# A change to a kernel

A Trainium2 kernel in Tile for eight cores. Each change is traced through the code before it is run; then its result is given, and at the end why.

## The inputs

From the reference program:

~~~python
D_MODEL = 1024
BATCH = 1
SEQ = 1024
DEPTH = 1
HEAD_DIM = 64
DA_HEADS = 8
DA_V_DIM = 2 * HEAD_DIM
NSA_HEADS = 16
NSA_GROUPS = 2
NSA_HPG = NSA_HEADS // NSA_GROUPS
CMP_BLOCK = 32
CMP_STRIDE = 16
CMP_HIDDEN = 256
SLC_BLOCK = 64
SLC_TOPN = 16
WIN = 512
Q_BLOCK = 128
SLC_Q_BLOCK = 64
D_FF = 2816
ROPE_THETA = 10000.0
EPS = 1e-6
NEG_INF = -1e30
FORCE_SCORE = 1e9
DA_QK_W = DA_HEADS * 2 * HEAD_DIM
DA_V_W = DA_HEADS * DA_V_DIM
NSA_Q_W = NSA_HEADS * HEAD_DIM
NSA_KV_W = NSA_GROUPS * HEAD_DIM
NSA_GATE_W = 3 * NSA_HEADS
IN_WIDTHS = (DA_QK_W, DA_QK_W, DA_V_W, NSA_Q_W) + (NSA_KV_W,) * 6 + (NSA_GATE_W, D_MODEL, D_MODEL)
D_IN = sum(IN_WIDTHS)
kernel_name = 'hybrid_diffattn_nsa_macaron'
_drawn_inputs = setup_float32
def setup_float32(seed: int = 0) -> dict:
    key = jax.random.key(0)
    ks = jax.random.split(key, 24)
    f32 = jnp.float32
    def w(k, shape, fan_in):
        return jax.random.normal(k, shape, f32) * fan_in ** -0.5
    def gain(k, shape):
        return 1.0 + 0.05 * jax.random.normal(k, shape, f32)
    return {
        'x': jax.random.normal(ks[0], (BATCH, SEQ, D_MODEL), f32),
        'ffn1_norm': gain(ks[1], (DEPTH, D_MODEL)),
        'ffn1_w1': w(ks[2], (DEPTH, D_MODEL, D_FF), D_MODEL),
        'ffn1_w3': w(ks[3], (DEPTH, D_MODEL, D_FF), D_MODEL),
        'ffn1_w2': w(ks[4], (DEPTH, D_FF, D_MODEL), D_FF),
        'mix_norm': gain(ks[5], (DEPTH, D_MODEL)),
        'w_in': w(ks[6], (DEPTH, D_MODEL, D_IN), D_MODEL),
        'da_lambda': 0.1 * jax.random.normal(ks[7], (DEPTH, 4, HEAD_DIM), f32),
        'da_head_norm': gain(ks[8], (DEPTH, DA_HEADS, DA_V_DIM)),
        'cmp_pos': 0.1 * jax.random.normal(ks[9], (DEPTH, 2, CMP_BLOCK, HEAD_DIM), f32),
        'cmp_w1': w(ks[10], (DEPTH, 2, CMP_BLOCK * HEAD_DIM, CMP_HIDDEN), CMP_BLOCK * HEAD_DIM),
        'cmp_w2': w(ks[11], (DEPTH, 2, CMP_HIDDEN, HEAD_DIM), CMP_HIDDEN),
        'w_proj_da': w(ks[12], (DEPTH, DA_V_W, D_MODEL), DA_V_W),
        'w_proj_nsa': w(ks[13], (DEPTH, NSA_Q_W, D_MODEL), NSA_Q_W),
        'w_out': w(ks[14], (DEPTH, D_MODEL, D_MODEL), D_MODEL),
        'ffn2_norm': gain(ks[15], (DEPTH, D_MODEL)),
        'ffn2_w1': w(ks[16], (DEPTH, D_MODEL, D_FF), D_MODEL),
        'ffn2_w3': w(ks[17], (DEPTH, D_MODEL, D_FF), D_MODEL),
        'ffn2_w2': w(ks[18], (DEPTH, D_FF, D_MODEL), D_FF),
        'final_norm': gain(ks[19], (D_MODEL,)),
    }
def setup_float32(seed=0):
    import zlib
    import numpy as np
    out = dict(_drawn_inputs(seed))
    spreads = {}
    factors = {'da_head_norm': 3.021, 'cmp_pos': 3.813, 'ffn2_norm': 3.138}
    for name, (base, spread) in spreads.items():
        noise = np.random.default_rng([zlib.crc32(name.encode()), seed]).standard_normal(out[name].shape)
        drawn = base * np.exp(spread * noise) if base else spread * noise
        out[name] = __import__('jax').numpy.asarray(drawn.astype(out[name].dtype))
    for name, factor in factors.items():
        out[name] = (out[name] * factor).astype(out[name].dtype)
    return out
def setup_inputs():
    return {k: jnp.asarray(v).astype(jnp.bfloat16) for k, v in setup_float32(0).items()}
~~~

## The kernel

This version passes the check below. Parts that the changes do not touch are left out, as marked.

~~~python
import numpy as np
import ml_dtypes
from concourse import mybir
import concourse.bass as bass
from concourse import masks
from concourse.libnrt import PhysicalAddress, get_dma_mask_from_physical, logical_to_physical_core_id
from concourse.kernels.custom_comms.mesh import tile_mesh_alltoall_device, tile_mesh_allgather_device
AF = mybir.ActivationFunctionType
AX = mybir.AxisListType
OP = mybir.AluOpType
BF = mybir.dt.bfloat16
F32 = mybir.dt.float32
G = [list(range(8))]
EPS = 1e-6
LIMIT = int(np.float32(560.0).view(np.int32))
def input_shard_spec():
    return {
        "x": (None, ("core_a", "core_b"), None),
        "ffn1_w1": (None, None, "hbm"),
        "ffn1_w3": (None, None, "hbm"),
        "ffn1_w2": (None, "hbm", None),
        "ffn2_w1": (None, None, "hbm"),
        "ffn2_w3": (None, None, "hbm"),
        "ffn2_w2": (None, "hbm", None),
        "da_head_norm": (None, ("core_a", "core_b", "hbm"), None),
    }
def peer(arm, rank):
    lg = arm.logical - arm.logical % 8 + rank
    ph = logical_to_physical_core_id(lg % 128, arm.node_id_4 & 1, trn_type="TRN2")
    return ph, PhysicalAddress.from_phys(ph)
def rope_table():
    i = (np.arange(128) % 32).astype(np.float32)
    inv = (1.0 / (np.float32(10000.0) ** (i * 2.0 / 64.0))).astype(np.float32)
    ang = np.arange(1024, dtype=np.float32)[None, :] * inv[:, None]
    return np.stack([np.cos(ang), np.sin(ang)], axis=1).astype(ml_dtypes.bfloat16)
def kernel(tc, ins, outs):
    nc = tc.nc
    with tc.sbuf_pool(name="c", bufs=1) as cp, tc.sbuf_pool(name="w", bufs=15) as wp, \
            tc.sbuf_pool(name="t", bufs=2) as tp, tc.sbuf_pool(name="p", bufs=8) as ptp, \
            tc.psum_pool(name="big", bufs=2) as pbig, tc.psum_pool(name="o", bufs=2) as po, \
            tc.psum_pool(name="m", bufs=2) as pm:
        with tc.manual_schedule(engines={mybir.EngineType.PE, mybir.EngineType.Activation, mybir.EngineType.DVE}):
            body(tc, nc, ins, outs, cp, wp, tp, ptp, pbig, po, pm)
def body(tc, nc, ins, outs, cp, wp, tp, ptp, pbig, po, pm):
    pid = nc.partition_id()
    ndep = mybir.DependencyInfo(mybir.DependencyClass.NoSync, mybir.DependencyReason.DATA)
    sdep = mybir.DependencyInfo(mybir.DependencyClass.Sync, mybir.DependencyReason.DATA)
    cs_d = nc.inline_tensor(rope_table())
    wz = cp.tile([128, 512], BF, name="wz")
    nc.vector.memset(wz[:], 0.0)
    warm = cp.tile([128, 2], F32, name="warm")
    nc.vector.memset(warm[:], 0.0)
    def keep_warm(n):
        ps = po.tile([128, 512], F32, name="o")
        for _ in range(n):
            nc.tensor.matmul(ps[:], lhsT=wz[:, 0:128], rhs=wz[:], start=True, stop=True)
    keep_warm(7)
    growr = cp.tile([128, 4096], BF, name="growr", tag="sdb")
    hgr = cp.tile([1, 128], BF, name="hgr")
# ... lines 60 to 63 left out
    xo = cp.tile([128, 1024], BF, name="xo", tag="xo")
    xt = cp.tile([128, 1024], BF, name="xt", tag="xt")
    half = (pid % 2) * 128
    nc.sync.dma_start(out=xo[:], in_=ins["x"][0, bass.ds(half, 128), :])
    nc.sync.dma_start(out=xt[:], in_=ins["x"][0, bass.ds(128 - half, 128), :])
    nc.scalar.activation(warm[:], warm[:], AF.Silu)
    ident_t = cp.tile([128, 128], BF, name="ident")
    masks.make_identity(nc, ident_t[:])
    ident = ident_t[:]
    ones = cp.tile([1, 128], BF, name="ones")
    nc.gpsimd.memset(ones[:], 1.0)
    mhalf = cp.tile([128, 8], F32, name="mhalf")
    nc.gpsimd.memset(mhalf[:], -0.5)
    dmas = []
    def stream_dma(out, in_):
        d = nc.sync.dma_start(out=out, in_=in_)
        if len(dmas) >= 3:
            tc.add_manual_dep(d.ins, dmas[-3].ins.name, sdep, reason="keep the DMA queue short")
        dmas.append(d)
        return d
    gates_dma = {}
    def wload(shape, src):
        n = int(np.prod(shape))
        t = wp.tile([128, 2048], BF, name="w")
        v = t[:, 0:n]
        if len(shape) == 2:
            v = v.rearrange("p (a b) -> p a b", a=shape[0])
        stream_dma(v, src)
        return v
# ... lines 93 to 115 left out
    grow = [cp.tile([128, 1024], BF, name=f"grow{i}") for i in range(4)]
    def gain_mm(i, n, out):
        nc.tensor.matmul(out, lhsT=ones[:], rhs=growr[0:1, i * 1024 + n * 512:i * 1024 + (n + 1) * 512], start=True, stop=True)
    for n in range(2):
        ps = pm.tile([128, 512], F32, name="m")
        gain_mm(0, n, ps[:])
        (nc.vector.tensor_copy if n else nc.scalar.copy)(grow[0][:, n * 512:(n + 1) * 512], ps[:])
    def v4(ap):
        return ap.rearrange("p (a b) -> p a b", a=4)
    class Norm:
        def __init__(self, g):
            self.g = g
            self.r = None
            self.ss = [tp.tile([128, 1], F32, name=f"ss{n}") for n in range(2)]
            self.xg = [tp.tile([128, 512], BF, name=f"xg{n}") for n in range(2)]
        def square(self, n, src, dve=False):
            junk = tp.tile([128, 512], BF, name=f"junk{int(dve)}", bufs=1)
            if dve:
                nc.vector.scalar_tensor_tensor(out=junk[:], in0=src, scalar=1.0, in1=src, op0=OP.mult, op1=OP.mult, accum_out=self.ss[n][:])
            else:
                nc.scalar.activation(junk[:], src, AF.Square, accum_out=self.ss[n][:])
        def scale(self, n, src):
            nc.vector.tensor_tensor(self.xg[n][:], src, self.g[:, n * 512:(n + 1) * 512], op=OP.mult)
        def sumsq(self):
            r = tp.tile([128, 1], F32, name="rs")
            nc.vector.tensor_scalar(r[:], self.ss[0][:], self.ss[1][:], 1024 * EPS, op0=OP.add, op1=OP.add)
            return r
        def prep(self):
            self.r = self.sumsq()
            nc.gpsimd.tensor_tensor(self.r[:], self.r[:], mhalf[:, 0:1], op=OP.pow)
        def finish(self, dst):
            if self.r is None:
                self.prep()
            r = self.r
            dg = tp.tile([128, 128], BF, name="dg")
            self.dg = nc.vector.tensor_scalar(dg[:], ident, r[:], 32.0, op0=OP.mult, op1=OP.mult)
            for n in range(2):
                ps = pm.tile([128, 512], F32, name="m")
                for c in range(4):
                    nc.tensor.matmul(ps[:, c * 128:(c + 1) * 128], lhsT=self.xg[n][:, c * 128:(c + 1) * 128], rhs=dg[:], start=True, stop=True)
                if n == 0:
                    self.last = nc.scalar.copy(dst[n][:], v4(ps[:]))
                else:
                    nc.vector.tensor_copy(dst[n][:], v4(ps[:]))
    def hpair(nm, **kw):
        return [cp.tile([128, 4, 128], BF, name=f"{nm}{n}", **({"tag": f"{kw['tag']}{n}"} if kw else {})) for n in range(2)]
    def join(own, oth):
        h = [cp.tile([128, 4, 256], BF, name=f"hj{n}", tag=f"hj{n}") for n in range(2)]
        for n in range(2):
            nc.vector.tensor_copy(h[n][:, :, 0:128], own[n][:])
        for n in range(2):
            nc.vector.tensor_copy(h[n][:, :, 128:256], oth[n][:])
        return h
    def pair_send(rxs, srcs, stream):
        with tc.collective(replica_groups=G, shared_outs=[a[:] for a in rxs], sems=1, stream=stream) as cc:
            for arm in tc.SwitchCoreId([mybir.EngineType.Pool], n=256):
                ph, pa = peer(arm, (arm.logical % 8) ^ 1)
                for rx, src in zip(rxs, srcs):
                    cc.remote_dma(rx[:], src[:], remote_sem=cc.sems[0], pid=pa.pnc, routing_id=pa.rid,
                                  dma_engine_mask=get_dma_mask_from_physical(arm.pa.phys, ph))
            cc.wait_inc(cc.sems[0], 16 * len(rxs), acquire=[a[:] for a in rxs])
    def ffn(hown, hoth, W, xin, xs, stream, consume, mid=None):
        l1, l2 = W
        gs = [ptp.tile([128, 2, 512], BF, name="pt") for _ in range(6)]
        g = [gs[f // 2][:, f % 2, 0:256] for f in range(11)]
        early = []
        for f in range(2):
            ps = pm.tile([128, 512], F32, name="m")
            early.append(ps)
            for w in range(2):
                for kd in range(8):
                    nc.tensor.matmul(ps[:, w * 256:w * 256 + 128], lhsT=l1[f][w][kd], rhs=hown[kd // 4][:, kd % 4, :], start=(kd == 0), stop=(kd == 7))
        hT = join(hown, hoth)
        for f in range(11):
            if f < 2:
                ps = early[f]
                for w in range(2):
                    for kd in range(8):
                        nc.tensor.matmul(ps[:, w * 256 + 128:w * 256 + 256], lhsT=l1[f][w][kd], rhs=hoth[kd // 4][:, kd % 4, :], start=(kd == 0), stop=(kd == 7))
            else:
                ps = pm.tile([128, 512], F32, name="m")
                for w in range(2):
                    for kd in range(8):
                        nc.tensor.matmul(ps[:, w * 256:w * 256 + 256], lhsT=l1[f][w][kd], rhs=hT[kd // 4][:, kd % 4, :], start=(kd == 0), stop=(kd == 7))
            s = tp.tile([128, 256], BF, name="sil")
            self_last[0] = nc.scalar.activation(s[:], ps[:, 0:256], AF.Silu)
            nc.vector.tensor_tensor(g[f], s[:], ps[:, 256:512], op=OP.mult)
        if mid is not None:
            mid()
        part = [cp.tile([128, 512], BF, name=f"part{n}", tag=f"part{n}") for n in range(2)]
        recv = [cp.tile([128, 512], BF, name=f"recv{stream}{n}") for n in range(2)]
        for hf in range(2):
            off = 128 if hf == 0 else 0
            for n in range(2):
                sl = slice(n * 512, (n + 1) * 512)
                ps = pm.tile([128, 512], F32, name="m") if hf == 0 else pbig.tile([128, 1024], F32, name="big")
                for f in range(11):
                    nc.tensor.matmul(ps[:, 0:512], lhsT=g[f][:, off:off + 128], rhs=l2[f][:, sl], start=(f == 0), stop=(f == 10))
                if hf == 0:
                    (nc.vector.tensor_copy if n == 0 else nc.scalar.copy)(part[n][:], ps[:, 0:512])
                else:
                    nc.vector.scalar_tensor_tensor(out=xs[n][:], in0=ps[:, 0:512], scalar=0.5, in1=xs[n][:], op0=OP.mult, op1=OP.add)
                    consume(n)
            if hf == 0:
                pair_send(recv, part, stream)
                for n in range(2):
                    nc.vector.scalar_tensor_tensor(out=xs[n][:], in0=recv[n][:], scalar=0.5, in1=xin[n], op0=OP.mult, op1=OP.add)
    self_last = [None, None]
    keep_warm(7)
# ... lines 225 to 227 left out
    for i, xx in enumerate((xo, xt)):
        for n in range(2):
            nms[i].square(n, xx[:, n * 512:(n + 1) * 512], dve=(n == 1))
        for n in range(2):
            nms[i].scale(n, xx[:, n * 512:(n + 1) * 512])
# ... lines 233 to 235 left out
    def gain_row(i, after):
        for n in range(2):
            ps = po.tile([128, 512], F32, name="o")
            gain_mm(i, n, ps[:])
            ev = nc.scalar.copy(grow[i][:, n * 512:(n + 1) * 512], ps[:])
            tc.add_manual_dep(ev.ins, after.ins.name, ndep, reason="off the critical path")
    gain_row(1, nms[1].last)
    mats = cp.tile([128, 2560], BF, name="mats")
    def mat(i):
        return mats[:, i * 128:(i + 1) * 128]
    m0 = nc.gpsimd.memset(mats[:, 128:1280], 0.0)
    tc.add_manual_dep(m0.ins, nms[1].dg.ins.name, sdep, reason="GpSimd free for the first norms")
    id3 = ident.rearrange("p (c d) -> p c d", c=2)
    m3 = [mat(i).rearrange("p (c d) -> p c d", c=2) for i in range(10)]
    nc.gpsimd.tensor_scalar(m3[1][:, :, 0:32], id3[:, :, 32:64], -1.0, None, op0=OP.mult)
    nc.gpsimd.tensor_copy(m3[1][:, :, 32:64], id3[:, :, 0:32])
    for g in range(2):
        for e in range(2):
            nc.gpsimd.tensor_copy(m3[2 + g][:, e, :], id3[:, g, :])
            nc.gpsimd.tensor_scalar(m3[4 + g][:, e, 0:32], id3[:, g, 32:64], -1.0, None, op0=OP.mult)
            nc.gpsimd.tensor_copy(m3[4 + g][:, e, 32:64], id3[:, g, 0:32])
            nc.gpsimd.tensor_copy(m3[6 + 2 * g + e][:, e, :], id3[:, g, :])
    tri, far, cmask = mat(10), mat(11), mats[:, 1536:2560]
    m1 = nc.gpsimd.memset(mats[:, 1280:2560], 1.0)
    tc.add_manual_dep(m1.ins, nms[1].dg.ins.name, sdep, reason="GpSimd free for the first norms")
    nc.gpsimd.affine_select(out=tri, in_=tri, pattern=[[1, 128]], compare_op=OP.is_ge, fill=0.0, base=0, channel_multiplier=-1)
    nc.gpsimd.affine_select(out=far, in_=far, pattern=[[-1, 128]], compare_op=OP.is_gt, fill=0.0, base=0, channel_multiplier=1)
    for e in range(2):
        sl = slice(64 * e, 64 * e + 64)
        nc.gpsimd.affine_select(out=cmask[sl], in_=cmask[sl], pattern=[[1, 1024]], compare_op=OP.is_ge, fill=0.0, base=-31, channel_multiplier=-16)
    cs = cp.tile([128, 2, 128], BF, name="cs")
    nc.scalar.dma_start(out=cs[:], in_=cs_d[:, :, bass.ds(pid * 128, 128)])
    pos = cp.tile([32, 128], BF, name="pos")
    nc.scalar.dma_start(out=pos[:], in_=ins["cmp_pos"][0].rearrange("s (i r) d -> (s i) (r d)", r=2))
    cw2 = cp.tile([128, 2, 2, 128], BF, name="cw2")
# ... lines 271 to 274 left out
    lamb = cp.tile([128, 4, 64], BF, name="lamb")
    nc.scalar.dma_start(out=lamb[:], in_=ins["da_lambda"][0].unsqueeze(0).to_broadcast([128, 4, 64]))
    xs = [cp.tile([128, 512], F32, name=f"x1{n}") for n in range(2)]
    nmx = Norm(grow[1])
    def mix_half(n):
        nmx.square(n, xs[n][:])
        nmx.scale(n, xs[n][:])
    ffn(hpr[0], hpr[1], W1, [xo[:, 0:512], xo[:, 512:1024]], xs, "s0", mix_half)
    hT = hpair("hm")
    hgp = pm.tile([128, 512], F32, name="m")
    nc.tensor.matmul(hgp[:, 0:1], lhsT=hgr[:], rhs=ones[0:1, 0:1], start=True, stop=True)
    hg = cp.tile([128, 1], F32, name="hg")
# ... lines 287 to 289 left out
    lt = cp.tile([128, 2, 64], F32, name="lt")
    l4 = lamb[:].rearrange("p (a b) d -> p a b d", b=2)
    nc.vector.tensor_tensor(lt[:], l4[:, :, 0, :], l4[:, :, 1, :], op=OP.mult)
    lsum = cp.tile([128, 2], F32, name="lsum")
    nc.vector.reduce_sum(lsum[:], lt[:], axis=AX.X)
    lexp = cp.tile([128, 2], F32, name="lexp")
    ex = nc.scalar.activation(lexp[:], lsum[:], AF.Exp)
    tc.add_manual_dep(ex.ins, nmx.last.ins.name, ndep, reason="table switch off the critical path")
    nlam = cp.tile([128, 1], F32, name="nlam")
# ... lines 299 to 301 left out
    def load_cols(c0, c1):
        return [(c, min(256, c1 - c), wload([8, min(256, c1 - c)], w_in[:, :, c:c + min(256, c1 - c)])) for c in range(c0, c1, 256)]
# ... lines 304 to 308 left out
    sda = cp.tile([128, 4096], BF, name="sda", tag="sda")[:][:, 0:2048].rearrange("p (a b) -> p a b", a=8)
    rxa = cp.tile([128, 8, 256], BF, name="rxa")
    sdb = cp.tile([128, 8, 512], BF, name="sdb", tag="sdb")
    rxb = cp.tile([128, 8, 512], BF, name="rxb")
    sd2 = cp.tile([128, 8, 400], BF, name="sd2")
    rx2 = cp.tile([128, 8, 400], BF, name="rx2")
    for o in (128, 194, 260):
        nc.gpsimd.memset(sd2[:, :, o:o + 2], 1.0)
    nc.gpsimd.memset(sd2[:, :, 396:400], 0.0)
    Cb = cs[:, 0, :].unsqueeze(1).to_broadcast([128, 4, 128])
    Sb = cs[:, 1, :].unsqueeze(1).to_broadcast([128, 4, 128])
    def colw(W, c, n):
        for c0, m, v in W:
            if c0 <= c and c + n <= c0 + m:
                return v[:, :, c - c0:c - c0 + n]
        raise AssertionError
    def projT(W, cols):
        ps = pm.tile([128, 512], F32, name="m")
        for i, c in enumerate(cols):
            w = colw(W, c, 128)
            for kd in range(8):
                nc.tensor.matmul(ps[:, i * 128:(i + 1) * 128], lhsT=w[:, kd, :], rhs=hT[kd // 4][:, kd % 4, :], start=(kd == 0), stop=(kd == 7))
        return ps
    ps = projT(Wsm, (4096, 4224, 4352, 4608))
    sm = tp.tile([128, 4, 128], BF, name="smr", bufs=1)
    nc.scalar.copy(sm[:], v4(ps[:]))
    ps = pm.tile([128, 512], F32, name="m")
# ... lines 336 to 345 left out
    ps = pm.tile([128, 512], F32, name="m")
# ... lines 347 to 356 left out
    rot = po.tile([128, 512], F32, name="o")
    nc.tensor.matmul(rot[:, 0:256], lhsT=mat(1), rhs=sm[:, 2:4, :], start=True, stop=True)
    Cb2, Sb2 = (cs[:, i, :].unsqueeze(1).to_broadcast([128, 2, 128]) for i in range(2))
    kt = [tp.tile([128, 2, 128], BF, name=f"kt{i}", tag=f"t{i + 1}") for i in range(2)]
# ... lines 361 to 363 left out
    pvs = [pbig.tile([128, 1024], F32, name="big") for _ in range(2)]
# ... lines 365 to 368 left out
    kk = po.tile([128, 512], F32, name="o")
# ... lines 370 to 376 left out
    nc.scalar.copy(sd2[:, 4:8, 0:128], v4(pvs[1][:, 0:512]))
    tile_mesh_alltoall_device(tc, rx2[:], sd2[:], replica_groups=G, stream="a2")
    ready = []
    jobs = [(W, base, sd, off, b) for (W, base, sd, off) in ((Wqda, 0, sda, 0), (Wkda, 1024, sda, 128), (Wqns, 3072, sdb, 0)) for b in range(2)]
    def rope_in(job):
        W, base, sd, off, b = job
        ps = projT(W, [base + (4 * b + i) * 128 for i in range(4)])
        if base == 3072:
            raw = sdb[:, 4 * b:4 * b + 4, 128:256]
        else:
            rawt = tp.tile([128, 512], BF, name="raw", tag="raw")
            raw = v4(rawt[:])
        nc.scalar.copy(raw, v4(ps[:]))
        return raw
    def rope_out(job, raw):
        W, base, sd, off, b = job
        t1 = tp.tile([128, 512], BF, name="t1", tag="t1")
        t2 = tp.tile([128, 512], BF, name="t2", tag="t2")
        rot = po.tile([128, 512], F32, name="o")
        nc.tensor.matmul(rot[:, 0:512], lhsT=mat(1), rhs=raw, start=True, stop=True)
        nc.vector.tensor_tensor(v4(t1[:]), raw, Cb, op=OP.mult)
        nc.vector.tensor_tensor(v4(t2[:]), v4(rot[:, 0:512]), Sb, op=OP.mult)
        self_last[1] = nc.vector.tensor_tensor(sd[:, 4 * b:4 * b + 4, off:off + 128], v4(t1[:]), v4(t2[:]), op=OP.add)
        ready.append(self_last[1])
        if base == 1024 and b == 1:
            tile_mesh_alltoall_device(tc, rxa[:], sda, replica_groups=G, stream="a1")
    posT = cp.tile([128, 32], BF, name="posT")
    ug = cp.tile([128, 4, 64], F32, name="ug")
    nc.gpsimd.memset(ug[:], 0.0)
    gel = cp.tile([128, 4, 2, 64], BF, name="gel")
    kcBD = cp.tile([128, 128], BF, name="kcBD")
    kcs = [[cp.tile([128, 512], BF, name=f"kcs{s}", tag=f"part{s}"), tp.tile([128, 512], BF, name=f"kcu{s}", tag=f"t{s + 1}")] for s in range(2)]
    u2 = cp.tile([128, 4, 64], F32, name="u2")
    cpt = [cp.tile([128, 512], BF, name=f"cpt{n}") for n in range(2)]
    vcBD = cp.tile([128, 2, 65], BF, name="vcBD")
    gt = cp.tile([128, 8, 6], F32, name="gt")
    nc.gpsimd.memset(kcBD[:], 0.0)
    nc.gpsimd.memset(vcBD[:], 0.0)
    for e in range(2):
        nc.gpsimd.memset(vcBD[64 * e:64 * e + 64, e, 64:65], 1.0)
    def cmp_pos_t():
        pps = pm.tile([128, 1024], BF, name="m")
        nc.tensor.transpose(pps[:, 0:32], pos[:], ident[0:32, 0:32])
        nc.vector.tensor_copy(posT[:], pps[:, 0:32])
    def cmp_in():
        nc.scalar.activation(gt[:], rx2[:, :, 390:396], AF.Tanh, scale=0.5)
        nc.vector.tensor_scalar(gt[:], gt[:], 0.5, 0.5, op0=OP.mult, op1=OP.add)
        for s in range(2):
            for a in range(2):
                p = posT[:, s * 16 + 8 * a:s * 16 + 8 * a + 8].unsqueeze(1).unsqueeze(1).to_broadcast([128, 8, 8, 8])
                nc.vector.tensor_tensor(kcs[s][a][:].rearrange("p (a b i) -> p a b i", a=8, b=8),
                                        rx2[:, :, 262 + 64 * s:326 + 64 * s].rearrange("p a (b i) -> p a b i", b=8), p, op=OP.add)
# ... lines 429 to 439 left out
    rope_out(jobs[5], raws[5])
    tile_mesh_alltoall_device(tc, rxb[:], sdb[:], replica_groups=G, stream="a4")
    cw1 = ins["cmp_w1"][0].rearrange("s (i p) h -> s p i h", p=128)
    n0 = len(dmas)
    Wc1 = [[wload([8, 256], cw1[s][:, 8 * a:8 * a + 8, :]) for a in range(2)] for s in range(2)]
    tc.add_manual_dep(dmas[n0 + 3].ins, ready[3].ins.name, sdep, reason="exchange first")
    Wga = load_cols(4912, 5936)
    Wgb = load_cols(5936, 6960)
    def load_rows(nm):
        src = ins[nm][0].rearrange("(n p) d -> p n d", p=128)
        r = []
        for c in range(0, 8, 2):
            a = wload([2, 1024], src[:, c:c + 2, :])
            r += [a[:, 0, :], a[:, 1, :]]
        return r
# ... lines 455 to 461 left out
    def cmp_hidden(s):
        if s == 0:
            hid.append(pm.tile([128, 512], F32, name="m"))
        hp = hid[0]
        for c in range(2):
            for i in range(16):
                nc.tensor.matmul(hp[:, (2 * s + c) * 64:(2 * s + c) * 64 + 63], lhsT=Wc1[s][i // 8][:, i % 8, c * 128:(c + 1) * 128],
                                 rhs=kcs[s][i // 8][:, i:i + 8 * 62 + 1:8], start=(i == 0), stop=(i == 15))
    def cmp_poly():
        nc.vector.tensor_copy(ug[:, :, 0:63], hid[0][:, 0:256].rearrange("p (a b) -> p a b", a=4)[:, :, 0:63])
        nc.vector.scalar_tensor_tensor(out=u2[:], in0=ug[:], scalar=0.044715, in1=ug[:], op0=OP.mult, op1=OP.mult)
        nc.vector.scalar_tensor_tensor(out=u2[:], in0=u2[:], scalar=1.0, in1=ug[:], op0=OP.add, op1=OP.mult)
    def cmp_gelu():
        nc.scalar.activation(u2[:], u2[:], AF.Tanh, scale=0.7978845608028654)
        for e in range(2):
            nc.vector.scalar_tensor_tensor(out=gel[:, :, e, :], in0=u2[:], scalar=1.0, in1=ug[:], op0=OP.add, op1=OP.mult)
    def cmp_kv():
        kb = pm.tile([128, 512], F32, name="m")
        for c in range(2):
            nc.tensor.matmul(kb[:, 0:64], lhsT=cw2[:, 0, c, :], rhs=gel[:, c, 0, :], start=(c == 0), stop=(c == 1))
        for c in range(2):
            nc.tensor.matmul(kb[:, 64:128], lhsT=gel[:, 2 + c, :, :].rearrange("p e n -> p (e n)"), rhs=cw2[:, 1, c, 0:64], start=(c == 0), stop=(c == 1))
        return lambda: cmp_kv_out(kb)
    def cmp_kv_out(kb):
        for e in range(2):
            sl = slice(64 * e, 64 * e + 64)
            nc.vector.tensor_scalar(kcBD[sl, sl], kb[sl, 0:64], 0.5, None, op0=OP.mult)
            nc.vector.tensor_scalar(vcBD[sl, e, 0:64], kb[sl, 64:128], 0.5, None, op0=OP.mult)
    def cmp_scores(hf):
        ps = pm.tile([128, 512], F32, name="m")
        for s in range(4):
            nc.tensor.matmul(ps[:, s * 128:(s + 1) * 128], lhsT=kcBD[:], rhs=rxb[:, 4 * hf + s, 128:256], start=True, stop=True)
        sl = slice(hf * 512, (hf + 1) * 512)
        nc.scalar.activation(cpt[hf][:], ps[:], AF.Exp, scale=0.125)
        return lambda: nc.vector.tensor_tensor(cpt[hf][:], cpt[hf][:], cmask[:, sl], op=OP.mult)
    sy = [cp.tile([128, 8, 128], BF, name=f"sy{w}") for w in range(2)]
    ry = [cp.tile([128, 8, 128], BF, name=f"ry{w}") for w in range(2)]
    def blocks(qb, window):
        T = 2 * qb
        lst = []
        for a in range(0, T, 2):
            if window and a < T - 4:
                continue
            if window and a == T - 4:
                lst.append(([(a + 1, 0, 256, 0), (a, 0, 128, 256)], "far"))
            else:
                lst.append(([(a, 0, 256, 0), (a + 1, 0, 256, 256)], None))
        lst.append(([(T, 0, 256, 0), (T + 1, 128, 128, 256)], "diag"))
        return lst
    class Group:
        def __init__(self, kind, qb):
# ... lines 513 to 515 left out
            self.units = []
            parts = [(rxa, 0, 128, 0, 129, 0, False)] if kind == "da" else \
                [(rxb, 0, 256, 130, 65, 130, False), (rxb, 0, 384, 196, 65, 260, True)]
            for pi, p in enumerate(parts):
# ... lines 520 to 527 left out
        def start(self):
            self.O = [po.tile([128, 512], F32, name="o") for _ in range(2)]
        def cmp(self):
            if self.kind == "ns":
                for i in range(2):
                    t = 2 * self.qb + i
                    mm = nc.tensor.matmul(self.O[i][:, 0:130], lhsT=cpt[t // 4][:, (t % 4) * 128:(t % 4 + 1) * 128],
                                          rhs=vcBD[:].rearrange("p a b -> p (a b)"), start=False, stop=False)
                    tc.add_manual_dep(mm.ins, self.first[i].ins.name, ndep, reason="bank start first")
                    self.lasts.setdefault(i, []).append(mm)
        def scores(self, u):
            (rx, qo, ko, _, _, _, _), pairs, mk, _, _ = u
            ps = pbig.tile([128, 2, 512], F32, name="big")
# ... lines 541 to 549 left out
            pt = ptp.tile([128, 2, 512], BF, name="pt")
            nc.scalar.activation(pt[:, :, 0:wd], ps[:, :, 0:wd], AF.Exp, scale=0.125)
            return pt
        def mask(self, u, pt):
            mk = u[2]
            if mk == "diag":
                v = pt[:].rearrange("p e (a b) -> p e a b", a=2)[:, :, :, 0:128]
                nc.vector.tensor_tensor(v, v, tri.unsqueeze(1).unsqueeze(1).to_broadcast([128, 2, 2, 128]), op=OP.mult)
            elif mk == "far":
                v = pt[:, :, 128:384].rearrange("p e (a b) -> p e a b", a=2)
                nc.vector.tensor_tensor(v, v, far.unsqueeze(1).unsqueeze(1).to_broadcast([128, 2, 2, 128]), op=OP.mult)
        def av(self, u, pt):
            (_, _, _, vo, vn, oc, _), pairs, mk, left, fin = u
            todo = sorted(((q0 + d) // 128, kc_, col + d) for (kc_, q0, n, col) in pairs for d in range(0, n, 128))
            for i, kc_, col in todo:
                left[i] -= 1
                for e in range(2):
                    key = (i, e, oc)
                    f = self.first.get(i)
                    mm = nc.tensor.matmul(self.O[i][:, oc + e * vn:oc + (e + 1) * vn], lhsT=pt[:, e, col:col + 128],
                                          rhs=rx2[:, kc_, vo:vo + vn], start=f is None, stop=fin and e == 1 and left[i] == 0)
                    if f is None:
                        self.first[i] = mm
                    elif key not in self.first:
                        tc.add_manual_dep(mm.ins, f.ins.name, ndep, reason="bank start first")
                    self.first[key] = mm
                    if left[i] == 0:
                        for l in self.lasts.get(i, []):
                            tc.add_manual_dep(mm.ins, l.ins.name, ndep, reason="bank stop last")
                        self.lasts.setdefault(i, []).append(mm)
        def finish(self):
            if self.kind == "da":
                ts = []
                for i in range(2):
                    Ov = self.O[i][:, 0:258].rearrange("p (e c) -> p e c", e=2)
                    rl = tp.tile([128, 2], F32, name="rl")
                    nc.vector.reciprocal(rl[:], Ov[:, :, 128])
                    t = tp.tile([128, 2, 128], F32, name="dat")
                    nc.vector.tensor_tensor(t[:], Ov[:, :, 0:128], rl[:].unsqueeze(2).to_broadcast([128, 2, 128]), op=OP.mult)
                    ts.append(t)
                def combine():
                    for i in range(2):
                        ov = oda[:, 2 * self.qb + i, :]
                        nc.vector.scalar_tensor_tensor(out=ov, in0=ts[i][:, 1, :], scalar=nlam[:], in1=ts[i][:, 0, :], op0=OP.mult, op1=OP.add)
                    da_square([2 * self.qb, 2 * self.qb + 1])
                return combine
            ts, rls = [], []
            Ovs = [self.O[i][:, 0:390].rearrange("p (x c) -> p x c", x=6) for i in range(2)]
            for i in range(2):
                rl = tp.tile([128, 6], F32, name="nrl")
                if self.qb == 0 and i == 0:
                    nc.vector.tensor_scalar(rl[:], Ovs[i][:, :, 64], 1e-30, None, op0=OP.max)
                    nc.vector.reciprocal(rl[:], rl[:])
                else:
                    nc.vector.reciprocal(rl[:], Ovs[i][:, :, 64])
                rls.append(rl)
            for i in range(2):
                rl = rls[i]
                nc.vector.tensor_tensor(rl[:].rearrange("p (b h) -> p b h", b=3), rl[:].rearrange("p (b h) -> p b h", b=3),
                                        gt[:, 2 * self.qb + i, :].rearrange("p (h b) -> p b h", b=3), op=OP.mult)
                t = tp.tile([128, 6, 64], BF, name="nst", bufs=4)
                nc.vector.tensor_tensor(t[:], Ovs[i][:, :, 0:64], rl[:].unsqueeze(2).to_broadcast([128, 6, 64]), op=OP.mult)
                ts.append(t)
            return ts
        def out_t(self, ts):
            tr = pm.tile([128, 512], F32, name="m")
            for i in range(2):
                tv = ts[i][:].rearrange("p (b h) d -> p b (h d)", b=3)
                for b in range(3):
                    nc.tensor.matmul(tr[:, i * 128:(i + 1) * 128], lhsT=tv[:, b, :], rhs=ident, start=(b == 0), stop=(b == 2))
            return lambda: nc.vector.tensor_copy(sy[1][:, 2 * self.qb:2 * self.qb + 2, :], tr[:, 0:256].rearrange("p (a b) -> p a b", a=2))
    gab = cp.tile([128, 2, 1024], BF, name="gab")
    def merge_gate(gi, n):
        w = (Wga, Wgb)[gi][n][2]
        ps = pm.tile([128, 512], F32, name="m")
        for kd in range(8):
            nc.tensor.matmul(ps[:, 0:256], lhsT=hT[kd // 4][:, kd % 4, :], rhs=w[:, kd, :], start=(kd == 0), stop=(kd == 7))
        return lambda: nc.scalar.activation(gab[:, gi, n * 256:(n + 1) * 256], ps[:, 0:256], AF.Tanh, scale=0.5)
    sdo = cp.tile([128, 2048], F32, name="oda", tag="sda")
    oda = sdo[:, 0:1024].rearrange("p (a b) -> p a b", a=8)
    dss = tp.tile([128, 8], F32, name="dss", bufs=1)
    da = {}
    def da_square(tiles):
        for i in tiles:
            junk = tp.tile([128, 8, 128], BF, name="dsq", bufs=1)[:, 0, :]
            nc.vector.scalar_tensor_tensor(out=junk, in0=oda[:, i, :], scalar=1.0, in1=oda[:, i, :], op0=OP.mult, op1=OP.mult, accum_out=dss[:, i:i + 1])
    def da_norm(yda):
        nc.vector.tensor_scalar(dss[:], dss[:], 128 * EPS, None, op0=OP.add)
        nc.gpsimd.tensor_tensor(dss[:], dss[:], mhalf[:], op=OP.pow)
        nc.gpsimd.tensor_tensor(yda[:], oda, dss[:].unsqueeze(2).to_broadcast([128, 8, 128]), op=OP.mult)
    def da_out(yda, tr):
        for i in range(8):
            nc.tensor.transpose(tr[:, i * 128:(i + 1) * 128], yda[:, i, :], ident)
        nc.vector.tensor_scalar(sy[0][:], tr[:].rearrange("p (a b) -> p a b", a=8), hg[:], None, op0=OP.mult)
    def da_norm_a():
        da["y"] = tp.tile([128, 8, 128], BF, name="day", bufs=1)
        da_norm(da["y"])
    def da_out_a():
        da_out(da["y"], pm.tile([128, 1024], BF, name="m"))
    ind = cp.tile([128, 2], BF, name="ind")
    nc.gpsimd.memset(ind[:], 0.0)
    for e in range(2):
        nc.gpsimd.memset(ind[64 * e:64 * e + 64, e:e + 1], 1.0)
    indf = cp.tile([128, 2], F32, name="indf")
    nc.gpsimd.tensor_copy(indf[:], ind[:])
    fl = cp.tile([128, 8], F32, name="fl")
    flb = [cp.tile([128, 1], BF, name=f"flb{w}") for w in range(2)]
    flr = [cp.tile([1, 1], F32, name=f"flr{w}") for w in range(2)]
# ... lines 658 to 660 left out
    def norm_sq(k):
        squares[k] = []
        for h in range(2 if k < 5 else 1):
            q = tp.tile([128, 512], BF, name="nsq", tag="raw")
            if k < 5:
                rx, o = norm_src[k]
                v = rx[:, 4 * h:4 * h + 4, o:o + 128]
                (nc.gpsimd if k < 4 else nc.vector).tensor_tensor(v4(q[:]), v, v, op=OP.mult)
            else:
                nc.vector.tensor_tensor(q[:, 0:128], kcBD[:], kcBD[:], op=OP.mult)
            squares[k].append(q)
    def norm_max(k):
        ps = pm.tile([128, 512], F32, name="m")
        n = 8 if k < 5 else 1
        for s in range(n):
            nc.tensor.matmul(ps[:, 2 * s:2 * s + 2], lhsT=squares[k][s // 4][:, (s % 4) * 128:(s % 4 + 1) * 128], rhs=ind[:], start=True, stop=True)
        return lambda: nc.vector.reduce_max(fl[:, k:k + 1], ps[:, 0:2 * n], axis=AX.X)
    def norm_red(w):
        nc.vector.reduce_max(flb[w][:], fl[:, 0:2] if w == 0 else fl[:, 2:6], axis=AX.X)
    def norm_all(w):
        tr = pm.tile([128, 1024], BF, name="m")
        nc.tensor.transpose(tr[0:1, 0:128], flb[w][:], ident)
        return lambda: nc.vector.reduce_max(flr[w][:], tr[0:1, 0:128], axis=AX.X)
    def norm_flag(w):
        flag.append(nc.values_load(flr[w][:].bitcast(mybir.dt.int32), skip_runtime_bounds_check_because="only compared with the limit"))
    def exact(w):
        fb = cp.tile([128, 2048], F32, name="fb", tag="sdb")
        S = fb[:, 0:1024]
        causal = fb[:, 1024:1984].bitcast(BF)
        window = sdo[:, 1024:1984].bitcast(BF)
        cmpm = sdo[:, 1984:2044].bitcast(BF)
        ps = pbig.tile([128, 1024], F32, name="big")
        O = po.tile([128, 512], F32, name="o")
        tr = pm.tile([128, 1024], BF, name="m")
        mx = tp.tile([128, 2], F32, name="fmx")
        r = tp.tile([128, 2], F32, name="fr")
        P = tp.tile([128, 8, 128], BF, name="fP", tag="dsq", bufs=1)
        Pf = P[:].rearrange("p a b -> p (a b)")
        pt = tp.tile([128, 8, 128], BF, name="day", bufs=1)
        y = tp.tile([128, 2, 128], F32, name="dat")
        yb = tp.tile([128, 128], BF, name="ns1")
        def strip(v, n, step, base):
            nc.gpsimd.memset(v, 0.0)
            nc.gpsimd.affine_select(out=v, in_=v, pattern=[[-step, n]], compare_op=OP.is_ge, fill=-1e30, base=base, channel_multiplier=1)
        strip(causal, 1920, 1, 896)
        if w == 1:
            strip(window, 1920, 1, 896)
            nc.gpsimd.affine_select(out=window, in_=window, pattern=[[1, 1920]], compare_op=OP.is_gt, fill=-1e30, base=512 - 896, channel_multiplier=-1)
            strip(cmpm, 120, 16, 16 * 56 - 31)
        def soft(rx, qo, ko, e, t, vo, vn, mask):
            nc.vector.tensor_scalar(yb[:].unsqueeze(1), rx[:, bass.ds(t, 1), qo:qo + 128], indf[:, e:e + 1], None, op0=OP.mult)
            for h in range(2):
                nc.tensor.matmul(ps[:, h * 512:(h + 1) * 512], lhsT=yb[:], rhs=rx[:, 4 * h:4 * h + 4, ko:ko + 128], start=True, stop=True)
            nc.vector.tensor_tensor(S, ps[:], mask[:, bass.ds(896 - 128 * t, 1024)], op=OP.add)
            nc.vector.reduce_max(mx[:, 0:1], S, axis=AX.X)
            nc.vector.tensor_scalar(mx[:, 0:1], mx[:, 0:1], -0.125, None, op0=OP.mult)
            nc.scalar.activation(Pf, S, AF.Exp, scale=0.125, bias=mx[:, 0:1])
            for j in range(8):
                nc.tensor.transpose(tr[:, j * 128:(j + 1) * 128], P[:, j, :], ident)
            nc.vector.tensor_copy(pt[:].rearrange("p a b -> p (a b)"), tr[:])
            for j in range(8):
                nc.tensor.matmul(O[:, 0:vn], lhsT=pt[:, j, :], rhs=rx2[:, j, vo:vo + vn], start=(j == 0), stop=(j == 7))
            nc.vector.reciprocal(r[:, 0:1], O[:, vn - 1:vn])
        with tc.For_i(0, 8) as t:
            if w == 0:
                ov = oda[:, bass.ds(t, 1), :]
                soft(rxa, 0, 128, 0, t, 0, 129, causal)
                nc.vector.tensor_scalar(ov, O[:, 0:128].unsqueeze(1), r[:, 0:1], None, op0=OP.mult)
                soft(rxa, 0, 128, 1, t, 0, 129, causal)
                nc.vector.tensor_scalar(r[:, 0:1], r[:, 0:1], nlam[:], None, op0=OP.mult)
                nc.vector.scalar_tensor_tensor(out=ov, in0=O[:, 0:128].unsqueeze(1), scalar=r[:, 0:1], in1=ov, op0=OP.mult, op1=OP.add)
            else:
                g = gt[:, bass.ds(t, 1), :].rearrange("p a (h b) -> p (a b) h", b=3)
                nc.vector.tensor_copy(yb[:].unsqueeze(1), rxb[:, bass.ds(t, 1), 128:256])
                nc.tensor.matmul(ps[:, 0:128], lhsT=yb[:], rhs=kcBD[:], start=True, stop=True)
                S2 = S[:, 0:128].rearrange("p (e n) -> p e n", e=2)
                nc.vector.tensor_tensor(S2, ps[:, 0:128].rearrange("p (e n) -> p e n", e=2),
                                        cmpm[:, bass.ds(56 - 8 * t, 64)].unsqueeze(1).to_broadcast([128, 2, 64]), op=OP.add)
                nc.vector.reduce_max(mx[:], S2, axis=AX.X)
                nc.vector.tensor_scalar(r[:], mx[:], -1e29, None, op0=OP.is_gt)
                nc.vector.tensor_tensor(r[:], r[:], g[:, 0, :], op=OP.mult)
                nc.vector.tensor_scalar(mx[:], mx[:], -0.125, None, op0=OP.mult)
                for e in range(2):
                    nc.scalar.activation(P[:, 0, 64 * e:64 * e + 64], S2[:, e, :], AF.Exp, scale=0.125, bias=mx[:, e:e + 1])
                nc.tensor.transpose(tr[:, 0:128], P[:, 0, :], ident)
                nc.vector.tensor_copy(pt[:, 0, :], tr[:, 0:128])
                nc.tensor.matmul(O[:, 0:130], lhsT=pt[:, 0, :], rhs=vcBD[:].rearrange("p a b -> p (a b)"), start=True, stop=True)
                nc.vector.reciprocal(mx[:], O[:, 0:130].rearrange("p (e c) -> p e c", e=2)[:, :, 64])
                nc.vector.tensor_tensor(r[:], r[:], mx[:], op=OP.mult)
                for e in range(2):
                    nc.vector.tensor_scalar(y[:, 0, 64 * e:64 * e + 64], O[:, 65 * e:65 * e + 64], r[:, e:e + 1], None, op0=OP.mult)
                for e in range(2):
                    for b, (ko, vo, mask) in ((1, (256, 130, causal)), (2, (384, 196, window))):
                        soft(rxb, 0, ko, e, t, vo, 65, mask)
                        nc.vector.tensor_tensor(r[:, 0:1], r[:, 0:1], g[:, b, e:e + 1], op=OP.mult)
                        yv = y[:, 0, 64 * e:64 * e + 64]
                        nc.vector.scalar_tensor_tensor(out=yv, in0=O[:, 0:64], scalar=r[:, 0:1], in1=yv, op0=OP.mult, op1=OP.add)
                nc.vector.tensor_copy(yb[:], y[:, 0, :])
                nc.tensor.transpose(tr[:, 0:128], yb[:], ident)
                nc.vector.tensor_copy(sy[1][:, bass.ds(t, 1), :], tr[:, 0:128].unsqueeze(1))
        if w == 0:
            for i in range(8):
                nc.vector.scalar_tensor_tensor(out=P[:, 0, :], in0=oda[:, i, :], scalar=1.0, in1=oda[:, i, :], op0=OP.mult, op1=OP.mult, accum_out=dss[:, i:i + 1])
            da_norm(pt)
            da_out(pt, tr)
    flat = []
    for kind, order in (("da", (3, 0, 2, 1)), ("ns", (2, 0, 3, 1))):
        for qb in order:
            gr = Group(kind, qb)
            for j, u in enumerate(gr.units):
                flat.append((gr, u, j == 0, j == len(gr.units) - 1))
    gates = [lambda gi=gi, n=n: merge_gate(gi, n) for gi in range(2) for n in range(4)]
    def hid1():
        cmp_hidden(1)
        return cmp_poly
    at = {3: [lambda: cmp_hidden(0)], 4: [hid1], 6: [cmp_gelu], 8: [cmp_kv], 11: [lambda: cmp_scores(1)], 12: [lambda: cmp_scores(0)]}
    for k, u in enumerate((9, 11, 13, 15, 17, 20, 22, 24)):
        at.setdefault(u, []).append(gates[k])
    for k, (u0, u1) in enumerate(((3, 6), (6, 9), (11, 15), (15, 18), (19, 21), (21, 22))):
        at.setdefault(u1, []).append(lambda k=k: norm_max(k))
        at.setdefault(u0, []).append(lambda k=k: norm_sq(k))
    for w, u, v in ((0, 11, 14), (1, 23, 26)):
        at.setdefault(u, []).append(lambda w=w: norm_red(w))
        at.setdefault(u + 1, []).append(lambda w=w: norm_all(w))
        at.setdefault(v, []).append(lambda w=w: norm_flag(w))
    SEND0 = 17
    def send(w):
        with tc.If(flag[w] > LIMIT, preferred_fallthrough_block=False):
            exact(w)
        tile_mesh_alltoall_device(tc, ry[w][:], sy[w][:], replica_groups=G, stream=f"a3{w}")
    pda = []
    def proj(w, n, ps):
        for c in range(8):
            nc.tensor.matmul(ps, lhsT=ry[w][:, c, :], rhs=(Wpda, Wpns)[w][c][:, n * 512:(n + 1) * 512], start=(c == 0), stop=(c == 7))
    pts = {}
    later = {}
    post = []
    LA = 2
    n_u = len(flat)
    for i in range(-LA, n_u):
        if i + LA < n_u:
            gr, u, _, _ = flat[i + LA]
            pts[i + LA] = gr.scores(u)
        if i >= 0:
            gr, u, isf, isl = flat[i]
            if isf:
                gr.start()
            elif isl:
                gr.cmp()
            gr.av(u, pts.pop(i))
        if 0 <= i + 1 < n_u:
            flat[i + 1][0].mask(flat[i + 1][1], pts[i + 1])
        if i >= 0:
            for f in post:
                f()
            post = []
            if isl:
                y = gr.finish()
                if gr.kind == "ns":
                    if i == n_u - 1:
                        pda.append(pbig.tile([128, 1024], F32, name="big"))
                        proj(0, 0, pda[0][:, 0:512])
                        gr.out_t(y)()
                    else:
                        later.setdefault(i + 2, []).append(lambda gr=gr, y=y: gr.out_t(y))
                else:
                    post.append(y)
                if gr.kind == "da" and flat[i + 1][0].kind == "ns":
                    later.setdefault(i + 1, []).append(da_norm_a)
                    later.setdefault(i + 6, []).append(da_out_a)
            for f in later.get(i, []) + at.get(i, []):
                r = f()
                if callable(r):
                    post.append(r)
            if i == SEND0:
                for f in post:
                    f()
                post = []
                assert isl
                send(0)
    send(1)
    proj(0, 1, pda[0][:, 512:1024])
    das = []
    for n in range(2):
        md = tp.tile([128, 512], BF, name="md0", tag="t1")
        nc.vector.scalar_tensor_tensor(out=md[:], in0=gab[:, 0, n * 512:(n + 1) * 512], scalar=1.0, in1=pda[0][:, n * 512:(n + 1) * 512], op0=OP.add, op1=OP.mult)
        das.append(md)
    keep_warm(4)
    mgs = []
    for n in range(2):
        sl = slice(n * 512, (n + 1) * 512)
        ps = pbig.tile([128, 1024], F32, name="big")
        proj(1, n, ps[:, 0:512])
        md = tp.tile([128, 512], BF, name="md1", tag="t2")
        nc.vector.scalar_tensor_tensor(out=md[:], in0=gab[:, 1, sl], scalar=1.0, in1=ps[:, 0:512], op0=OP.add, op1=OP.mult)
        mg = tp.tile([128, 512], BF, name="mg", tag="raw")
        nc.vector.tensor_tensor(mg[:], das[n][:], md[:], op=OP.add)
        mgs.append(mg)
    mt = []
    for n in range(2):
        tr = pm.tile([128, 1024], BF, name="m")
        for c in range(4):
            nc.tensor.transpose(tr[:, c * 128:(c + 1) * 128], mgs[n][:, c * 128:(c + 1) * 128], ident)
        mT = tp.tile([128, 4, 128], BF, name="mT")
        nc.scalar.copy(mT[:], v4(tr[:, 0:512]))
        mt.append(mT)
        if n == 0:
            keep_warm(4)
    nc.scalar.activation(warm[:], mt[1][:, 3, 0:2], AF.Silu)
    nm2 = Norm(grow[2])
    wps = [po.tile([128, 512], F32, name="o"), pbig.tile([128, 1024], F32, name="big")]
    for n in range(2):
        sl = slice(n * 512, (n + 1) * 512)
        for c in range(8):
            nc.tensor.matmul(wps[n][:, 0:512], lhsT=mt[c // 4][:, c % 4, :], rhs=Wout[c][:, sl], start=(c == 0), stop=(c == 7))
        nc.vector.scalar_tensor_tensor(out=xs[n][:], in0=wps[n][:, 0:512], scalar=0.5, in1=xs[n][:], op0=OP.mult, op1=OP.add)
        nm2.square(n, xs[n][:])
        nm2.scale(n, xs[n][:])
    h2 = hpair("h2", tag="ho")
    h2r = hpair("h2r")
    keep_warm(10)
    nm2.finish(h2)
    pair_send(h2r, h2, "s1")
    allr = [cp.tile([128, 8, 512], BF, name="allr0", tag="sdb"), cp.tile([128, 8, 512], BF, name="allr1", tag="sda")]
    rs8 = cp.tile([128, 8, 1], F32, name="rs8")
    nmf = Norm(grow[3])
    def fin(n):
        nmf.scale(n, xs[n][:])
        tile_mesh_allgather_device(tc, allr[n][:], nmf.xg[n][:], "R p f -> S p R f", replica_groups=G, stream=f"g{n}")
        nmf.square(n, xs[n][:])
    def mid():
        w = nc.scalar.activation(warm[:], mhalf[:, 0:2], AF.Abs_reciprocal_sqrt)
        tc.add_manual_dep(w.ins, self_last[0].ins.name, ndep, reason="table switch after the last silu")
    ffn(h2, h2r, W2, [t[:] for t in xs], xs, "s2", fin, mid)
    r = nmf.sumsq()
    rr = tp.tile([128, 1], F32, name="r32")
    nc.scalar.activation(rr[:], r[:], AF.Abs_reciprocal_sqrt, scale=1.0 / 1024)
    tile_mesh_allgather_device(tc, rs8[:], rr[:], "R p f -> S p R f", replica_groups=G, stream="g2")
    dst = outs[0][0].rearrange("(r p) d -> p r d", p=128)
    for n in range(2):
        for c in range(0, 8, 2):
            o = ptp.tile([128, 2, 512], BF, name="pt")
            for k in range(2):
                if c == 6:
                    nc.scalar.mul(o[:, k, :], allr[n][:, c + k, :], rs8[:, c + k, :])
                else:
                    nc.vector.tensor_scalar(o[:, k, :], allr[n][:, c + k, :], rs8[:, c + k, :], None, op0=OP.mult)
            nc.sync.dma_start(out=dst[:, c:c + 2, n * 512:(n + 1) * 512], in_=o[:])
~~~

## The check

Each version is built for the chip and then run in the instruction-level simulator with its race detector on. The run must end, and the outputs must be finite and agree with the reference within bounds. A version can fail by a data race, a semaphore race, a deadlock, NaN or inf, wrong values, a read of memory that it has not written, or a refusal by the build. The simulator fills memory that was never written with NaN and refuses most reads of bytes that still belong to an earlier tile. Tile gives a tile its slot at its first write; tiles of one tag take their slots in the order in which the code first writes them, while other ready work may be reordered; a deadlock over slots is found when the kernel is built.

## Change 1, to the kernel above

~~~diff
--- before.py
+++ after.py
@@ -882,12 +882,10 @@
     nm2.finish(h2)
     pair_send(h2r, h2, "s1")
     allr = [cp.tile([128, 8, 512], BF, name="allr0", tag="sdb"), cp.tile([128, 8, 512], BF, name="allr1", tag="sda")]
-    rs8 = cp.tile([128, 8, 1], F32, name="rs8")
     nmf = Norm(grow[3])
     def fin(n):
+        nmf.square(n, xs[n][:])
         nmf.scale(n, xs[n][:])
-        tile_mesh_allgather_device(tc, allr[n][:], nmf.xg[n][:], "R p f -> S p R f", replica_groups=G, stream=f"g{n}")
-        nmf.square(n, xs[n][:])
     def mid():
         w = nc.scalar.activation(warm[:], mhalf[:, 0:2], AF.Abs_reciprocal_sqrt)
         tc.add_manual_dep(w.ins, self_last[0].ins.name, ndep, reason="table switch after the last silu")
@@ -895,14 +893,20 @@
     r = nmf.sumsq()
     rr = tp.tile([128, 1], F32, name="r32")
     nc.scalar.activation(rr[:], r[:], AF.Abs_reciprocal_sqrt, scale=1.0 / 1024)
-    tile_mesh_allgather_device(tc, rs8[:], rr[:], "R p f -> S p R f", replica_groups=G, stream="g2")
+    fo = [tp.tile([128, 512], BF, name=f"fo{n}", tag=f"t{n + 1}") for n in range(2)]
+    for n in range(2):
+        nc.vector.tensor_scalar(fo[n][:], nmf.xg[n][:], rr[:], None, op0=OP.mult)
+    with tc.collective(replica_groups=G, shared_outs=[t[:] for t in allr], sems=1, stream="g0") as cc:
+        for arm in tc.SwitchCoreId([mybir.EngineType.Pool], n=256):
+            ph, pa = peer(arm, 0)
+            me = arm.logical % 8
+            for n in range(2):
+                cc.remote_dma(allr[n][:, me, :], fo[n][:], remote_sem=cc.sems[0], pid=pa.pnc, routing_id=pa.rid,
+                              dma_engine_mask=get_dma_mask_from_physical(arm.pa.phys, ph))
+            if me == 0:
+                inc = sum(bin(get_dma_mask_from_physical(peer(arm, r)[0], ph)).count("1") for r in range(8))
+                cc.wait_inc(cc.sems[0], 2 * inc, acquire=[t[:] for t in allr])
     dst = outs[0][0].rearrange("(r p) d -> p r d", p=128)
     for n in range(2):
         for c in range(0, 8, 2):
-            o = ptp.tile([128, 2, 512], BF, name="pt")
-            for k in range(2):
-                if c == 6:
-                    nc.scalar.mul(o[:, k, :], allr[n][:, c + k, :], rs8[:, c + k, :])
-                else:
-                    nc.vector.tensor_scalar(o[:, k, :], allr[n][:, c + k, :], rs8[:, c + k, :], None, op0=OP.mult)
-            nc.sync.dma_start(out=dst[:, c:c + 2, n * 512:(n + 1) * 512], in_=o[:])
+            nc.sync.dma_start(out=dst[:, c:c + 2, n * 512:(n + 1) * 512], in_=allr[n][:, c:c + 2, :])
~~~

### Trace

1. Hunks in order.
 - `rs8` is removed: a [128, 8, 1] F32 tile in pool `c`.
 - `fin(n)` now runs `nmf.square(n, ...)` and then `nmf.scale(n, ...)`. The allgathers on streams `g0` and `g1` go away.
 - The `g2` allgather of `rr` goes away. Two tiles `fo0` and `fo1`, [128, 512] BF, on tags `t1` and `t2` of pool `t`, receive `xg * rr`.
 - A hand-written collective on stream `g0` with one semaphore sends `fo[n]` into `allr[n][:, me, :]` of rank 0. Only the arm with `me == 0` contains a `wait_inc`.
 - The output loop drops the `ptp` tiles and the scaling, and stores `allr[n][:, c:c + 2, :]` directly.

2. `fin`. `square` reads `xs[n]` on ScalarE into `junk0` with the accumulator in `ss[n]`. `scale` reads `xs[n]` on VectorE into `xg[n]`. `consume(n)` is called after the `scalar_tensor_tensor` that writes `xs[n]`, so both readers have their producer. Neither reads the other's result, so swapping them changes no value.

3. `fo`. Shapes: `nmf.xg[n]` is [128, 512] BF and `rr` is [128, 1] F32. The instruction is `tensor_scalar` with a per-partition scalar, which VectorE accepts; every operand is in SBUF and starts at partition 0. `rr` is written by the `activation` just above, and the scalar read is a tile access, so it is ordered. Value: the earlier code rounded `xg` to bf16, gathered it, and multiplied by the gathered `rs8` of the source rank. The new code multiplies the same bf16 `xg` by that same rank's `rr` before sending. The arithmetic per row is the same.

4. Slots of `fo`. Tag `t1` has two slots in pool `t`, and its largest tiles are also 128 x 512 BF (`kt0` is 2 x 128, `kcu0` 512, `md0` 512). The two `md0` tiles were the last users of `t1`; they are read when `mg` is formed, well before `fo`. Tag `t2` is the same with `md1`. One new tile per tag takes the freed slot. No growth in bytes; `rs8` frees 32 bytes per partition.

5. Addressing inside the arm. `arm.logical % 8` is used as an ordinary integer by `pair_send`, so `me` indexes `allr[n]` statically. Trips: rank 0 writes `allr[n][:, 0, :]`, rank 3 writes `[:, 3, :]`, rank 7 writes `[:, 7, :]`, all on the core from `peer(arm, 0)`. The eight slices are disjoint, each 512 BF elements, and `fo[n]` matches in shape. Together they cover all of rank 0's `allr[n]`, 8 x 512.

6. Semaphore on rank 0. Each of eight ranks, rank 0 included, sends two DMAs. `inc` sums the set bits of the eight masks, and the wait is for `2 * inc`. Is this in conflict with `16 * len(rxs)` in `pair_send`? There one peer sends two DMAs and the wait is 32, thus 16 per DMA. If every mask has 16 bits, `inc` is 128 and the wait is 256, which agrees. Whether a mask can hold fewer bits, and what a remote DMA then adds, is not printed. The wait counts the full sum of both DMAs of all ranks, so a partial count does not satisfy it under that reading. No fault follows from printed lines here.

7. Receiving slots on rank 0. `allr0` takes the `sdb` slot and `allr1` the `sda` slot. Before them stand `sdb`/`fb` and `oda`. Could a remote write arrive while rank 0 still uses those? Both tiles are listed in `shared_outs`, as `pair_send` lists `recv`, and `pair_send` likewise has no explicit ready exchange in the body. The readiness of the destination is therefore left to the collective context, whose code is not printed. `sdb`'s last use is the `a4` exchange or `exact`, and `oda`'s is `da_norm` or `exact`, both far earlier. Open only as to the unseen context.

8. Ranks 1 to 7. Who writes their `allr`? The send lines name `pid=pa.pnc` with `ph, pa = peer(arm, 0)` in every arm, so every remote write lands on rank 0. The old allgathers, which filled `allr[n]` on all eight ranks, are gone. No local instruction writes `allr[n]` either: the only remaining mentions are `shared_outs`, the remote destination, the acquire and the store. On rank 5, for example, zero of the 8 x 512 elements per partition in either tile are written.

9. What reads them there? The final loop is outside the switch and has no rank test: `nc.sync.dma_start(out=dst[:, c:c + 2, ...], in_=allr[n][:, c:c + 2, :])` for n = 0, 1 and c = 0, 2, 4, 6. All eight stores run on every rank. On rank 5 the first store reads `allr[0][:, 0:2, :]`, in the `sdb` slot. Those physical bytes last held `sdb`, or `fb` if `exact` ran; the `sda` slot under `allr1` last held `oda`. Listing a tile in `shared_outs` claims it but carries no data into it.

10. Does anything save the read? The `wait_inc` with `acquire=[t[:] for t in allr]` is inside `if me == 0`, so on ranks 1 to 7 not even a wait stands before the store. That does not hang them, since they wait for no data, but it leaves bytes of an earlier tile, or bytes without any write under the new tile, being read by the store. The check refuses most reads of bytes still belonging to an earlier tile, and a read of memory not written. Could only rank 0's output matter for the value comparison? Possibly, but the illegal read occurs on the other ranks before any comparison.

11. Store shape on rank 0. `dst[:, c:c + 2, n * 512:(n + 1) * 512]` is [128, 2, 512] and the source slice is [128, 2, 512] BF; the partition is dim 0 on the SBUF side. This store is a plain same-dtype DMA if the output is bf16, as with the removed `o` tiles. Rank 0 is sound after its wait.

12. Weighing. Rank 0's path closes, subject to the unseen collective context. Ranks 1 to 7 store `allr` tiles that no line ever fills for them, and this happens on every schedule. If the slot change left the bytes as fresh NaN, the same read would surface as non-finite output (E); if old finite data were allowed through, as wrong values on those ranks (F). The check's rule about earlier-tile or unwritten bytes meets the read first. The remaining room for a pass is that the simulated check treats `shared_outs` as written and compares only rank 0. The forecast is a refused read of stale or unwritten memory at the first output store on a rank other than 0.

Verdict before the run: it reads memory that it has not written, or goes out of bounds (chance of passing: 27 in 100).

### Result

The version read memory that it had not written, or went out of bounds.

~~~text
concourse.bass_interp.WorkerFailure: Worker process crashed during simulation: 6 (exit code 1)
Worker 6 raised RuntimeError: Attempt to read data for sbuf tensor allr0_3663 (id: 330) accessed memory that's potentially conflicting with
- sdb_1248 (line 311, id: 124)
~~~

## Trying a fix

Steps 8 to 10 found it: worker 6 is a core whose `allr0` nothing fills, so the store reads the slot of `sdb_1248`. Every core's `dst` needs all rows, so the repair delivers scaled `fo[n]` to all eight rather than suppress seven outputs; `allr1` shares the slip.

~~~diff
--- before.py
+++ after.py
@@ -897,14 +897,5 @@
     for n in range(2):
         nc.vector.tensor_scalar(fo[n][:], nmf.xg[n][:], rr[:], None, op0=OP.mult)
-    with tc.collective(replica_groups=G, shared_outs=[t[:] for t in allr], sems=1, stream="g0") as cc:
-        for arm in tc.SwitchCoreId([mybir.EngineType.Pool], n=256):
-            ph, pa = peer(arm, 0)
-            me = arm.logical % 8
-            for n in range(2):
-                cc.remote_dma(allr[n][:, me, :], fo[n][:], remote_sem=cc.sems[0], pid=pa.pnc, routing_id=pa.rid,
-                              dma_engine_mask=get_dma_mask_from_physical(arm.pa.phys, ph))
-            if me == 0:
-                inc = sum(bin(get_dma_mask_from_physical(peer(arm, r)[0], ph)).count("1") for r in range(8))
-                cc.wait_inc(cc.sems[0], 2 * inc, acquire=[t[:] for t in allr])
+        tile_mesh_allgather_device(tc, allr[n][:], fo[n][:], "R p f -> S p R f", replica_groups=G, stream=f"g{n}")
     dst = outs[0][0].rearrange("(r p) d -> p r d", p=128)
     for n in range(2):
~~~

Each allgather writes all eight [128, 512] slices of `allr[n]` on every core and orders the stores after their arrival, as the passing kernel did with `xg[n]`. The local scaling, the dropped third exchange and the direct store stay. New risks are small: the two `fo` tiles as sources on tags `t1` and `t2`, whose `md` tiles are spent, and a store straight from a gathered tile. No hand-computed semaphore count remains. Chance of passing: 93 in 100.

The patched version passed the check.

The run confirms that with every core's `allr` filled the stores are legal; the patched version was not run on a chip. The patch cures the fault, but gives up the sends to rank 0 alone, keeping the local scaling and direct store. "Every core's `dst` needs all rows" is unproven: no printed line says which cores' outputs are compared. "No hand-computed semaphore count remains" holds for this exchange only: `pair_send` still waits for `16 * len(rxs)`. A rank test around the stores is another place to mend, untried.

## Why change 1 failed

The rule, given by the check's text and borne out by the message, is that most reads of bytes that still belong to an earlier tile are refused, the read of `allr0` by this store among them. `acquire=` orders the stores but writes no data. In the original kernel the allgathers on streams `g0` and `g1` filled `allr` on every rank, and the stores read the scaled `o` tiles.

On a chip the failing store would likely write stale bytes to those ranks' outputs, where only the checker objects, as rank 0's slices are all sent (not run). The simulator pass settles nothing about the chip.

The trace in hindsight. The forecast was right. Steps 8 and 9 decided it: seven ranks receive nothing, and all eight stores (2 column halves by 4 pairs of row blocks) run on each. Step 10 is false where it says "not even a wait stands before the store". A dependent after the join waits for the largest count over the arms, and the join pads the others, so ranks 1 to 7 are ordered too, and it is the padding, not the lack of a wait that step 10 gives, that keeps them from hanging. The patched version drops the `2 * inc` wait and the hand-written sends, so its pass leaves the doubt of step 6 open, and that of step 7 for this collective.

To carry over. When an all-ranks gather is replaced by sends to one rank, check every later read of the receiving tile on the other ranks. A name in `shared_outs` or `acquire` supplied no data here, so such a read needs data written on that rank or a rank test.
